# A change to a kernel

A Trainium2 kernel in raw Bass. Each change is traced through the code before it is run; then its result is given, and at the end why.

## The inputs

From the reference program:

~~~python
D_MODEL = 1024
BATCH = 1
SEQ = 256
DEPTH = 1
LRU_WIDTH = 512
LRU_BLOCKS = 8
LRU_BD = LRU_WIDTH // LRU_BLOCKS
LRU_C = 8.0
CONV_W = 4
DIFF_HEADS = 4
DIFF_HD = 64
DIFF_QBLK = 128
SWA_HEADS = 8
SWA_KV_HEADS = 2
SWA_GROUP = SWA_HEADS // SWA_KV_HEADS
SWA_HD = 64
WINDOW = 128
SWA_BLK = WINDOW
N_BRANCHES = 3
BRANCH_WIDTH = 512
REL_BUCKETS = 32
REL_MAX_DIST = 128
N_ATTN_HEADS = DIFF_HEADS + SWA_HEADS
N_EXPERTS = 32
TOP_K = 4
D_FF = 1024
SWIGLU_LIMIT = 7.0
SWIGLU_ALPHA = 1.702
MOE_BLK = 128
NORM_EPS = 1e-6
NEG_INF = -1e30
IN_SPLITS = (LRU_WIDTH, LRU_WIDTH,
             DIFF_HEADS * 2 * DIFF_HD, DIFF_HEADS * 2 * DIFF_HD, DIFF_HEADS * 2 * DIFF_HD,
             SWA_HEADS * SWA_HD, SWA_KV_HEADS * SWA_HD, SWA_KV_HEADS * SWA_HD,
             N_BRANCHES * D_MODEL)
IN_WIDTH = sum(IN_SPLITS)
MEM_LEN = 256
SSM_WIDTH = 512
SSM_GROUP = 16
SSM_GROUPS = SSM_WIDTH // SSM_GROUP
SSM_STATE = 64
DSA_HEADS = 8
DSA_HEAD_DIM = 64
IDX_HEADS = 4
IDX_DIM = 64
def setup_inputs(seed=0):
    out = dict(first_inputs(seed))
    for name, value in second_inputs(seed + 1).items():
        if name != "x":
            out[name + "_2"] = value
    return out
def setup_inputs(seed=0):
    import zlib
    import numpy as np
    out = dict(_drawn_inputs(seed))
    spreads = {}
    factors = {'norm_mix': 3.009,
     'lru_ba': 8.0,
     'lru_bx': 8.0,
     'diff_qnorm': 3.5,
     'diff_knorm': 8.0,
     'diff_subln': 3.221,
     'swa_qnorm': 6.079,
     'swa_knorm': 4.982,
     'swa_sinks': 5.72,
     'b1': 4.225,
     'b2': 5.015,
     'g_mem_2': 8.0,
     'lam_re_2': 200.0,
     'c_re_2': 175.616,
     'g_q_2': 30.292,
     'g_k_2': 28.281,
     'g_qm_2': 8.0,
     'g_km_2': 8.0,
     'b_expert_2': 34.092,
     'lam_im_2': 64.0,
     'log_dt_2': 64.0,
     'b_re_2': 64.0,
     'b_im_2': 64.0,
     'c_im_2': 64.0,
     'w_glu_2': 4.536,
     'g_ffn_2': 6.79,
     'b_group_2': 8.0}
    for name, (base, spread) in spreads.items():
        noise = np.random.default_rng([zlib.crc32(name.encode()), seed]).standard_normal(out[name].shape)
        drawn = base * np.exp(spread * noise) if base else spread * noise
        out[name] = jnp.asarray(drawn.astype(out[name].dtype))
    for name, factor in factors.items():
        out[name] = (out[name] * factor).astype(out[name].dtype)
    return out
~~~

## The kernel

This version passes the check below. Parts that the changes do not touch are left out, as marked.

~~~python
import math
from contextlib import ExitStack
import numpy as np
import concourse.bass as bass
from concourse import mybir
ALU = mybir.AluOpType
ACT = mybir.ActivationFunctionType
F32 = mybir.dt.float32
I32 = mybir.dt.int32
AX = mybir.AxisListType.X
NSLOT = 7
SLOT = 4096
NEG = -1.0e30
LOW = -3.0e38
NE = 32
# ... lines 16 to 21 left out
ALL = (0, 1, 2, 3, 4, 5, 6, 7)
# ... lines 23 to 44 left out
        self.e, self.sem, self.n, self.met = e, sem, 0, {}
    def wait_ge(self, sem, value):
        if self.met.get(id(sem), 0) < value:
            self.e.wait_ge(sem, value)
            self.met[id(sem)] = value
# ... lines 50 to 57 left out
    def mark(self):
        return (self.sem, self.n)
def bc(ap, axis, shape):
    return ap.unsqueeze(axis).to_broadcast(shape)
def kpn(w):
    return w.rearrange("(k p) n -> p k n", p=128)
# ... lines 64 to 72 left out
def build(nc, a, out, ctx):
    sem = lambda name: ctx.enter_context(nc.semaphore(name))
    s_pe, s_act, s_dve, s_pool = (sem(n) for n in ("s_pe", "s_act", "s_dve", "s_pool"))
# ... lines 76 to 78 left out
        sem(n) for n in ("s_rt", "s_b1", "s_b2", "s_pos", "s_ssm", "s_bc", "s_r2", "s_out"))
# ... lines 80 to 85 left out
    psum = ctx.enter_context(nc.psum_tensor("ps", [128, 4096], F32))
    banks = [psum[:, 512 * i:512 * i + 512] for i in range(8)]
    gd = nc.dram_tensor("bias_rows", (12, 384), F32).ap()
    pe, act, dve, pool, got, wts, slot, bank = (Marks(0) for _ in range(8))
    read = Marks((s_pe, 0))
    tables = (pe, act, dve, pool, got, wts, slot, bank, read)
    def A(off, *shape, part=None):
        n = int(np.prod(shape))
        return cut(ar[:, off:off + n] if part is None else ar[part[0]:part[1], off:off + n], shape)
    def RG_(i, off, *shape):
        n = int(np.prod(shape))
        return cut(ring[:, i * SLOT + off:i * SLOT + off + n], shape)
    def ps(*name):
        return banks[bank[name if len(name) > 1 else name[0]]]
# ... lines 100 to 104 left out
    XV, XNV, YV = A(X, 2, 1024), A(XN, 2, 1024), A(Y, 2, 1024)
    HV = A(HT, 8, 256)
    GM, GF = A(GMo, 1024), A(GFo, 1024)
    KMT, VM = A(KMTo, 4, 256), A(VMo, 2, 512)
    ident, j8, ones, iota, upper = (A(CST + 128 * i, 128) for i in range(5))
    VC = A(VCo, 128)
    CMB, RK, CO_, CNI = A(COL, 2, 32), A(COL + 64, 2, 32), A(COL + 128, 2, 32), A(COL + 192, 32)
# ... lines 112 to 120 left out
    A1, A2, cc, sp, spt, halfb = cols(8), cols(8), cols(8), cols(4), cols(4), cols(8)
# ... lines 122 to 126 left out
    FLG = [small[:, 100 + 2 * i:102 + 2 * i] for i in range(2)]
    rows, row_at = {}, [0]
# ... lines 129 to 141 left out
        rows[name] = row_at[0]
# ... lines 143 to 165 left out
    MEMT = A(Y, 8, 256)
# ... lines 167 to 177 stand in the diff
    CT, SEL = A(10256, 256, part=(0, 32)), A(10512, 2, 32)
    AT = [A(2048 * i, 8, 256) for i in range(2)]
    TMP = [[A(4096 + 768 * i + 256 * j, 256) for j in range(3)] for i in range(2)]
    B1P = A(6144, 2048, part=(0, 32))
    OD2, OM, OSS, QMT = A(6144, 4, 256), A(7168, 4, 256), A(8192, 4, 256), A(9216, 4, 256)
    PT_TMP = 6144
# ... lines 184 to 188 left out
    TAB = ring[:, 4 * SLOT:6 * SLOT].rearrange("p (j f n) -> p j f n", j=16, f=2)
# ... lines 190 to 202 left out
    MSK, RL, VAL, SCO = A(GMo + 960, 2, 256), A(8192, 4, 256), A(GMo + 1472, 256), A(GMo + 1728, 256)
    KD, KID = A(GMo + 1472, 2, 128), A(GMo + 1728, 2, 128)
    NJ = A(7168, 2048)
    W36, B36 = A(9216, 8, 36), A(9504, 36)
# ... lines 207 to 212 left out
    HALF = lambda h: slice(512 * h, 512 * h + 512)
    TB = lambda tb: slice(128 * tb, 128 * tb + 128)
    def fetcher(q, sems, done, tag=()):
        held, turn, count = [None] * NSLOT, {}, [0] * NSLOT
        def fetch(name, src, *shape, lane):
            k = turn.get(lane, 0)
            turn[lane] = k + 1
            i = lane[k % len(lane)]
            if held[i] is not None:
                q.wait_ge(done, pe[("free",) + held[i]])
            q.e.dma_start(RG_(i, 0, *shape), src).then_inc(sems[i], 16)
            count[i] += 16
            held[i] = tag + name
            slot[tag + name], wts[tag + name] = i, count[i]
        return fetch
    def sync(q):
        fetch = fetcher(q, s_w, s_pe)
# ... lines 230 to 237 left out
        for name, c0, n in (("xr", 0, 512), ("gr", 512, 512), ("dq", 1024, 512), ("dk", 1536, 512),
                            ("dv", 2048, 512), ("sq", 2560, 512), ("skv", 3072, 256)):
# ... lines 240 to 242 left out
        for n in (0, 2, 1):
            for h in range(2):
                fetch(("br", n, h), kpn(a["w_branch"][0, n])[:, :, HALF(h)], 4, 512, lane=d1)
        for h in range(2):
            fetch(("wo", 1, h), kpn(a["w_out"][0])[:, :, HALF(h)], 8, 512, lane=d1)
# ... lines 248 to 259 stand in the diff
            fetch((name,), w_in2[:, :, c0:c0 + n], 8, n, lane=d2)
# ... lines 261 to 263 left out
        for n in (2, 1, 0):
            for h in range(2):
                fetch(("up", n, h), kpn((a["w_up_ssm_2"], a["w_up_dsa_2"], a["w_up_mem_2"])[n][0])[:, :, HALF(h)],
                      4, 512, lane=d2)
# ... lines 268 to 279 stand in the diff
            q.e.dma_start(out[0, 128 * tb:128 * tb + 128, :], XV[:, tb, :]).then_inc(s_out, 16)
        q.wait_ge(s_out, 32)
    class Tensor:
        def __init__(self, t, sems, tag=()):
            self.t, self.sems, self.tag, self.held, self.turn = t, sems, tag, {}, {}
        def claim(self, *name, lane=ALL):
            name = name if len(name) > 1 else name[0]
            k = self.turn.get(lane, 0)
            self.turn[lane] = k + 1
            i = lane[k % len(lane)]
            if i in self.held:
                self.t.wait_ge(*read[self.held[i]])
            self.held[i] = name
            bank[name] = i
            return banks[i]
        def weights(self, *name):
            name = self.tag + name
            self.t.wait_ge(self.sems[slot[name]], wts[name])
            return slot[name]
        def free(self, *name):
            pe[("free",) + self.tag + name] = self.t.n
        def sums(self, o, pairs):
# ... lines 302 to 312 stand in the diff
        tensor_start(t, w)
# ... lines 314 to 319 left out
    def tensor_start(t, w):
# ... lines 321 to 328 left out
        def ada(p, h):
            i = w.weights("ada", p, h)
            W = RG_(i, 0, 8, 512)
# ... lines 332 to 384 left out
    def tensor_features(t, w, name, src=None):
        for k in range(8):
            b = w.claim(name, k)
            for tb in range(2):
                ins = t.e.transpose(b[:, TB(tb)], (XNV if src is None else src)[:, tb, TB(k)], ident)
            pe[name, k] = t(ins)
    def proj_f(t, w, name):
        W = RG_(w.weights(name), 0, 8, 512)
# ... lines 393 to 397 left out
        W = RG_(w.weights(name), 0, 8, n)
        for tb in range(2):
# ... lines 400 to 403 left out
        c, tb, half = i // 4, i // 2 % 2, i % 2
        if half == 0:
            w.claim("gate", blk, c, tb, lane=FILL)
        W = RG_(w.weights("gate", blk, c), 0, 8, 512)
# ... lines 408 to 495 left out
    def tensor_merge(t, w, blk, name, srcs, order):
        for n in order:
            t.wait_ge(s_dve, dve["branch", blk, n])
            for h in range(2):
                W = RG_(w.weights(name, n, h), 0, 4, 512)
# ... lines 501 to 507 left out
    def tensor_out(t, w, blk):
# ... lines 509 to 511 left out
        W = [RG_(w.weights("wo", blk, h), 0, 8, 512) for h in range(2)]
        for tb in range(2):
            for h in range(2):
                b = w.claim("wo", blk, tb, h)
                pe["wo", blk, tb, h] = w.sums(b[:, :], [(MT[:, k, TB(tb)], W[h][:, k, :]) for k in range(8)])
# ... lines 517 to 522 stand in the diff
        for tb in range(2):
            pe["rt", m, tb] = w.sums(b[:, 64 * tb:64 * tb + n], [(HV[:, k, TB(tb)], W[:, k, :]) for k in range(8)])
        for k in range(0, 8, 2):
# ... lines 526 to 532 stand in the diff
        w.sums(b[:, 0:32], [(upper, SEL[:, 0, :])])
        w.sums(b[:, 32:64], [(upper, SEL[:, 1, :]), (ones, SEL[:, 0, :])])
        pe["rk", m] = w.sums(b[:, 64:96], [(ones, SEL[:, 0, :]), (ones, SEL[:, 1, :])])
# ... lines 536 to 543 stand in the diff
            b = w.claim("hg", m, u, h, lane=lane)
            for k in range(4):
                pe["hg", m, u, h, k] = w.sums(b[:, TB(k)], [(XNV[:, tb, TB(4 * h + k)], SB[u % 2][:, tb, :])
# ... lines 547 to 556 stand in the diff
        tensor_features(t, w, "h2")
# ... lines 558 to 561 left out
        for tb in range(2):
# ... lines 563 to 566 left out
        for tb in range(2):
# ... lines 568 to 571 left out
        t.wait_ge(s_dve, dve["flag", 1])
# ... lines 573 to 629 stand in the diff
        tensor_features(t, w, "h3")
# ... lines 631 to 639 left out
        for i in range(2):
# ... lines 641 to 646 left out
            t.wait_ge(s_bc, got["bc"])
# ... lines 648 to 729 left out
        t.wait_ge(s_act, act["yg"])
        W = RG_(w.weights("glu"), 0, 4, 512)
# ... lines 732 to 737 left out
    def tensor_moe2(t, w):
        e = t.e
# ... lines 740 to 778 stand in the diff
    class Region:
        def __init__(self, q, m, sem_):
# ... lines 781 to 783 left out
            flag = FLG[m - 1][0:1, 0:1].bitcast(I32)
            q.wait_ge(s_dve, dve["flag", m])
# ... lines 786 to 790 left out
        def __exit__(self, *exc):
            if exc[0] is None:
                p_pe, p_act, p_dve, _ = past_sems[self.m - 1]
# ... lines 794 to 796 left out
    def sync_past1(q):
        p_pe, p_act, p_dve, p_w = past_sems[0]
# ... lines 799 to 806 left out
    def sync_past2(q):
        p_pe, p_act, p_dve, p_w = past_sems[1]
        with Region(q, 2, None) as r:
            fetch = fetcher(r, p_w, p_pe, ("past2",))
# ... lines 811 to 815 left out
    def down(t, w, m, x, nk, name):
        for h in range(2):
            W = RG_(w.weights(name, x, h), 0, nk, 512)
# ... lines 819 to 822 left out
    def tensor_past1(t):
        pe["end", 1] = t.n
# ... lines 825 to 831 stand in the diff
                for s in range(4):
                    W = RG_(w.weights("w1", x, s), 0, 8, 512)
                    for f in range(2):
                        b = w.claim("p1", x, 2 * s + f)
                        for par in range(2):
                            c0 = 256 * f + par
# ... lines 838 to 843 left out
                r.wait_ge(p_dve, dve["pa", 1, x])
                down(r, w, 1, x, 8, "w2")
            pe["past", 1] = r.n
    def tensor_past2(t):
        pe["end", 2] = t.n
        p_pe, p_act, p_dve, p_w = past_sems[1]
        with Region(t, 2, p_pe) as r:
            w = Tensor(r, p_w, ("past2",))
            for x in range(NE):
                for f in range(4):
                    W = [RG_(w.weights(nm, x), 0, 8, 512) for nm in ("w_gate_2", "w_up_2")]
# ... lines 855 to 860 left out
                r.wait_ge(p_dve, dve["pa", 2, x])
# ... lines 862 to 872 left out
    def vector_past1(q):
        dve["end", 1] = q.n
        p_pe, p_act, p_dve, p_w = past_sems[0]
        with Region(q, 1, p_dve) as v:
            for k in range(8):
                v.wait_ge(p_pe, pe["ph", k])
                n = v(v.own.tensor_copy(HV[:, k, :], ps("ph", k)[:, 0:256]))
                read["ph", k] = v.mark()
            dve["ph"] = n
            for x in range(NE):
                for f in range(8):
                    glu, lin, sg = TMP[f % 2]
# ... lines 885 to 897 left out
    def vector_past2(q):
        dve["end", 2] = q.n
        p_pe, p_act, p_dve, p_w = past_sems[1]
# ... lines 901 to 915 left out
    def scalar_past1(q):
        act["end", 1] = q.n
        p_pe, p_act, p_dve, p_w = past_sems[0]
        with Region(q, 1, p_act) as s:
            for x in range(NE):
                for f in range(8):
                    s.wait_ge(p_dve, dve["pglu", x, f])
# ... lines 923 to 926 left out
        p_pe, p_act, p_dve, p_w = past_sems[1]
# ... lines 928 to 944 left out
        for tb in range(2):
# ... lines 946 to 950 left out
        for tb in range(2):
# ... lines 952 to 963 left out
    def turned_v(v, name, dst, n, gain, after=None):
# ... lines 965 to 981 left out
        v(v.own.scalar_tensor_tensor(out=cc, in0=cc, scalar=1.0, in1=vcol("c", 0, 8), op0=ALU.add, op1=ALU.mult))
# ... lines 983 to 1033 left out
        for A_, nm, p in ((A1, "norm_mix", 0), (A2, "norm_ffn", 1)):
# ... lines 1035 to 1077 left out
        v(v.own.scalar_tensor_tensor(out=XR, in0=XR, scalar=1.0, in1=bc(sp, 2, [128, 4, 256]),
                                     op0=ALU.add, op1=ALU.mult))
        dve["rg"] = v.n
        v(v.own.scalar_tensor_tensor(out=XC, in0=IG, scalar=1.0, in1=XC, op0=ALU.add, op1=ALU.mult))
        v.wait_ge(s_act, act["aa"])
        v(v.own.tensor_tensor(IG, AA, AA, ALU.mult))
        dve["mult"] = v(v.own.scalar_tensor_tensor(out=XR, in0=IG, scalar=1.0, in1=XR, op0=ALU.add, op1=ALU.mult))
# ... lines 1085 to 1155 left out
        for tb in range(2):
# ... lines 1157 to 1179 left out
    def vector_ranks(v, m, cap):
        v(v.own.tensor_scalar(SEL, CMB, 0.0, None, ALU.not_equal))
        dve["sel", m] = v.n
        v.wait_ge(s_pe, pe["rk", m])
        b = ps("rk", m)
        rk = b[:, 0:64].rearrange("p (b n) -> p b n", b=2)
        v(v.own.tensor_scalar(CO_, rk, float(cap), None, ALU.is_ge))
        v(v.own.tensor_tensor(CO_, CO_, CMB, ALU.mult))
        v(v.own.scalar_tensor_tensor(out=RK, in0=rk, scalar=1.0, in1=SEL, op0=ALU.add, op1=ALU.mult))
        v(v.own.tensor_scalar(RK, RK, -1.0, None, ALU.add))
        if m == 1:
            v(v.own.tensor_copy(CNI.bitcast(I32), b[:, 64:96]))
        F = FLG[m - 1]
        v(v.own.tensor_reduce(F[:, 0:1], b[:, 64:96], AX, ALU.max))
# ... lines 1194 to 1218 stand in the diff
        v(v.own.reciprocal(rx, ssx))
        dve["xn2"] = scaled_rows(v, XNV, XV, rx)
# ... lines 1221 to 1227 left out
        for tb in range(2):
            v(v.own.max(TOP[:, tb, :], E[:, tb, :]))
        dve["nm", 1] = v(v.own.tensor_scalar(NM, TOP[:, :, 0], -1.0, None, ALU.mult))
        v(v.own.memset(TOP[:, :, 4:8], LOW))
        for tb in range(2):
# ... lines 1233 to 1235 left out
        v(v.own.tensor_tensor(CMB, CMB, E2[:, :, 0:32], ALU.mult))
        v(v.own.tensor_reduce(SM, CMB, AX, ALU.add))
# ... lines 1238 to 1244 stand in the diff
        for tb in range(2):
            for h in range(2):
                v.wait_ge(s_pe, pe["y0", tb, h])
# ... lines 1248 to 1275 stand in the diff
        v(v.own.tensor_scalar(k, k, MAGIC, None, ALU.add))
# ... lines 1277 to 1280 left out
    def vector_dense2(v):
        for tb in range(2):
# ... lines 1283 to 1305 left out
        own = KD
        v(v.own.tensor_tensor(own, PR.rearrange("p (b q) -> p b q", b=2), bc(ident, 1, [128, 2, 128]), ALU.mult))
        v(v.own.tensor_reduce(POS, own, AX, ALU.add))
        for tb in range(2):
# ... lines 1310 to 1360 left out
        w1, w2 = (NJ[:, 896 * i:896 * i + 896].rearrange("p (b h w) -> p b h w", b=2, w=32) for i in range(2))
# ... lines 1362 to 1430 left out
        for c in range(4):
# ... lines 1432 to 1447 left out
            C, S = TAB[:, js, 0, :], TAB[:, js, 1, :]
# ... lines 1449 to 1460 left out
        for tb in range(2):
# ... lines 1462 to 1466 left out
    def vector_moe2(v):
# ... lines 1468 to 1480 left out
        for tb in range(2):
            v(v.own.max(T8[:, tb, :], E16[:, tb, :]))
        dve["nm", 2] = v(v.own.tensor_scalar(NM, T8[:, :, 0], -1.0, None, ALU.mult))
        v(v.own.memset(T8[:, :, 1:8], LOW))
        for tb in range(2):
# ... lines 1486 to 1492 left out
        for tb in range(2):
            v(v.own.max(T8[:, tb, :], E40[:, tb, :]))
        v.wait_ge(s_act, act["gg"])
        dve["nm", 3] = v(v.own.tensor_scalar(NM, T8[:, :, 0], -1.0, None, ALU.mult))
        v(v.own.reciprocal(GG, GS2))
        v(v.own.memset(T8[:, :, 2:8], LOW))
        for tb in range(2):
# ... lines 1500 to 1503 left out
        v(v.own.tensor_reduce(GS2, EX, AX, ALU.add))
# ... lines 1505 to 1529 stand in the diff
        scalar_moe1(s)
# ... lines 1531 to 1538 left out
        for tb in range(2):
            n = s(s.own.activation(junk[:, tb, :], src[:, tb, :], ACT.Square, accum_out=ss[:, tb:tb + 1]))
        act["sq", name] = n
    def scalar_start(s):
# ... lines 1543 to 1554 left out
        for name, src, n in vecs:
            width = 64 if name in ("dqn", "dkn", "sqn", "skn") else 128
            for o in range(0, 128, width):
                e.dma_start(VR[rows[name]:rows[name] + n, o:o + width], src).then_inc(s_vr, 16)
# ... lines 1559 to 1562 left out
        for W, nm in ((WA, "lru_wa"), (WX, "lru_wx")):
            for hf in range(2):
                r = slice(64 * hf, 64 * hf + 64)
                e.dma_start(W[r, :, r], a[nm][0].rearrange("(c h) i j -> h i c j", h=2)[hf]).then_inc(s_wa, 16)
# ... lines 1567 to 1570 left out
        e.dma_start(WR1, kpn(a["w_router"][0])).then_inc(s_rt, 16)
# ... lines 1572 to 1579 left out
        s(s.own.activation(spt, spt, ACT.Exp, scale=-1.0))
# ... lines 1581 to 1598 left out
        for tb in range(2):
# ... lines 1600 to 1604 left out
        c, tb = g // 2, g % 2
# ... lines 1606 to 1634 left out
    def scalar_dense1(s):
# ... lines 1636 to 1655 left out
        for tb in range(2):
# ... lines 1657 to 1681 left out
        for tb in range(2):
# ... lines 1683 to 1691 left out
            k += 16
# ... lines 1693 to 1708 stand in the diff
            if u > 1:
                s.wait_ge(s_pe, l1(u - 2))
# ... lines 1711 to 1714 left out
    def scalar_moe1(s):
        scalar_again(s, 1)
        s.e.dma_start(B1R, a["b1"][0]).then_inc(s_b1, 16)
        s.wait_ge(s_dve, dve["nm", 1])
# ... lines 1719 to 1753 stand in the diff
            s.wait_ge(s_dve, dve["x2", tb])
            n = s(s.own.activation(XNV[:, tb, :], XV[:, tb, :], ACT.Square, accum_out=ssx[:, tb:tb + 1]))
# ... lines 1756 to 1765 left out
        for C, nm in ((CR, "c_re_2"), (CI, "c_im_2")):
# ... lines 1767 to 1792 left out
        for tb in range(2):
# ... lines 1794 to 1832 left out
        e.dma_start(W36[:, :, 0:4], kpn(a["w_group_2"][0])).then_inc(s_r2, 16)
        e.dma_start(W36[:, :, 4:36], kpn(a["w_expert_2"][0])).then_inc(s_r2, 16)
# ... lines 1835 to 1842 left out
        for f in range(4):
            s.wait_ge(s_pe, pe["glu", f])
            n = s(s.own.activation(SGT[:, f, :], ps("glu", f)[:, 0:256], ACT.Sigmoid))
# ... lines 1846 to 1848 left out
        for tb in range(2):
# ... lines 1850 to 1853 left out
    def scalar_moe2(s):
        scalar_again(s, 2)
        s.wait_ge(s_dve, dve["nm", 2])
        for tb in range(2):
# ... lines 1858 to 1860 left out
        s.wait_ge(s_dve, dve["nm", 3])
        for tb in range(2):
            n = s(s.own.activation(EX[:, tb, :], E40[:, tb, 0:32], ACT.Exp, bias=NM[:, tb:tb + 1]))
# ... lines 1864 to 1875 stand in the diff
                s.wait_ge(s_pe, pe["l2_2", u - 2, 1])
            act["at2", u] = s(s.own.activation(ATB[u % 2][:, 0:4, :],
# ... lines 1878 to 1887 stand in the diff
# ... lines 1888 to 1896 left out
        while n < 256:
            c0, s0, c1, s1 = (TAB[:, :, f, k:k + 1] for k in (n - 1, 1) for f in range(2))
# ... lines 1899 to 1921 left out
    block = ctx.enter_context(nc.Block())
# ... lines 1923 to 1978 left out
~~~

## The check

Each version is built for the chip and then run in the instruction-level simulator with its race detector on. The run must end, and the outputs must be finite and agree with the reference within bounds. A version can fail by a data race, a semaphore race, a deadlock, NaN or inf, wrong values, a read of memory that it has not written, or a refusal by the build. The simulator fills memory that was never written with NaN and refuses most reads of bytes that still belong to an earlier tile.

## Change 1, to the kernel above

~~~diff
--- before.py
+++ after.py
@@ -167,11 +167,12 @@
     OTMP = [A(HT + 512 * i, 512) for i in range(2)]
     HGB = [A(1024 * i, 8, 128) for i in range(2)]
     ATB = [A(2048 + 1024 * i, 8, 128) for i in range(2)]
-    ACB, YGB = A(4096, 4, 256), A(5120, 1024)
-    SB = [A(6144 + 256 * i, 2, 128) for i in range(2)]
-    SWB = A(6656, 2, 128)
-    SWT = [A(6912 + 256 * i, 256) for i in range(2)]
-    TM = [A(7424 + 768 * i, 768) for i in range(2)]
+    ACB, YG_ = A(4096, 4, 256), [A(5120 + 1024 * i, 1024) for i in range(2)]
+    SB = [A(7168 + 256 * i, 2, 128) for i in range(2)]
+    SWB = A(7680, 2, 2, 128)
+    SWT = [A(8192 + 512 * i, 2, 256) for i in range(2)]
+    TM = [A(9216 + 768 * i, 768) for i in range(2)]
+    AC2 = A(4096, 512)
     B1R = A(HT, 2048, part=(0, 32))
     L, E, E2 = A(10000, 2, 32), A(10064, 2, 40), A(10144, 2, 40)
     TOP, NM, SM = A(10224, 2, 8), A(10240, 2), A(10242, 2)
@@ -248,12 +249,13 @@
         q.wait_ge(s_pe, pe["br", 1, 1, 1])
         q.wait_ge(s_dve, dve["od"])
         for u in range(NE):
-            w1, w2 = kpn(a["w1"][0, u]), kpn(a["w2"][0, u])
-            for j in range(2):
-                for h in range(2):
-                    fetch(("w1", u, j, h), w1[:, :, HALF(2 * h + j)], 8, 512, lane=(0, 1, 2, 3, 4, 5, 6))
-            for h in range(2):
-                fetch(("w2", u, h), w2[:, :, HALF(h)], 8, 512, lane=(0, 1, 2, 3, 4, 5, 6))
+            w1, w2 = a["w1"][0, u], a["w2"][0, u]
+            for c in range(4):
+                fetch(("w1", u, c), w1[256 * c:256 * c + 256, :].rearrange("(p r) n -> p r n", r=2), 2, 2048,
+                      lane=ALL[:7])
+            for g in range(2):
+                fetch(("w2", u, g), w2[512 * g:512 * g + 512, :].rearrange("(s p r) n -> p s r n", s=2, r=2),
+                      2, 2, 1024, lane=ALL[:7])
         sync_past1(q)
         d2 = (0, 1, 2)
         for name, c0, n in (("u", 0, 512), ("q2", 512, 512), ("kqi", 1024, 452), ("qm", 1476, 512)):
@@ -268,12 +270,11 @@
         for h in range(2):
             fetch(("wo", 2, h), kpn(a["w_out_2"][0])[:, :, HALF(h)], 8, 512, lane=d2)
         q.wait_ge(s_pe, pe["up", 0, 1, 1])
-        for u in range(NE // 2):
-            for nm in ("w_gate_2", "w_up_2"):
-                for i in range(2):
-                    fetch((nm, u, i), kpn(a[nm][0, 2 * u + i]), 8, 512, lane=(3, 4, 5, 6, 0, 1, 2))
-            for i in range(2):
-                fetch(("w_down_2", u, i), kpn(a["w_down_2"][0, 2 * u + i]), 4, 1024, lane=(3, 4, 5, 6, 0, 1, 2))
+        for u in range(NE // 4):
+            for nm, r in (("w_gate_2", 8), ("w_up_2", 8), ("w_down_2", 4)):
+                for i in range(4):
+                    fetch((nm, u, i), a[nm][0, 4 * u + i].rearrange("(p r) n -> p r n", r=r), r, SLOT // r,
+                          lane=(3, 4, 5, 6, 0, 1, 2))
         sync_past2(q)
         for tb in range(2):
             q.wait_ge(s_dve, dve["out", tb])
@@ -302,11 +303,10 @@
             for i, (l, r) in enumerate(pairs):
                 ins = self.t.e.matmul(o, l, r, start=(i == 0), stop=(i == len(pairs) - 1))
             return self.t(ins)
-        def halves(self, outs, pairs):
-            n = len(pairs[0])
-            for i in range(n):
-                for h in range(2):
-                    ins = self.t.e.matmul(outs[h], pairs[h][i][0], pairs[h][i][1], start=(i == 0), stop=(i == n - 1))
+        def quarters(self, b, steps):
+            for k, four in enumerate(steps):
+                for i, (l, r) in enumerate(four):
+                    ins = self.t.e.matmul(b[32 * i:32 * i + 32, :], l, r, start=(k == 0), stop=(k == len(steps) - 1))
             return ins
     def tensor(t):
         w = Tensor(t, s_w)
@@ -517,6 +517,16 @@
                 if tb == 1:
                     w.free("wo", blk, h)
     TL1, TL2, HL, YL = (4, 5, 6), (3, 4, 5), (0, 1, 2), (6, 7)
+    flag = lambda u: CNI.bitcast(I32)[0:1, u:u + 1]
+    def either(q, u, limit, body):
+        n, met = q.n, dict(q.met)
+        count = q.e.value_load(flag(u))
+        with q.e.If(count > limit):
+            body()
+        q.met = met
+        with q.e.Else():
+            q.e.wait_ge(q.sem, n)
+            q.e.nop().then_inc(q.sem, q.n - n)
     def tensor_route(t, w, m, W, n, cap):
         b = w.claim("rt", m)
         t.wait_ge((s_rt, s_r2)[m - 1], got["rt", m])
@@ -526,7 +536,7 @@
             b = w.claim("rows", m, k)
             for i in range(2):
                 for tb in range(2):
-                    ins = t.e.transpose(b[:, TB(2 * i + tb)], HV[:, k + i, TB(tb)], ident)
+                    ins = t.e.transpose(b[:, TB(2 * tb + i)], HV[:, k + i, TB(tb)], ident)
             pe["rows", m, k] = t(ins)
         t.wait_ge(s_dve, dve["sel", m])
         b = w.claim("rk", m)
@@ -536,8 +546,9 @@
     def gather(t, w, m, u, lane):
         b = w.claim("swt", m, u, lane=lane)
         t.wait_ge(s_dve, dve["sel", m, u])
-        for tb in range(2):
-            ins = t.e.transpose(b[:, TB(tb)], SWB[:, tb, :], ident)
+        for i in range(2 if m == 1 else 1):
+            for tb in range(2):
+                ins = t.e.transpose(b[:, TB(2 * i + tb)], SWB[:, i, tb, :], ident)
         pe["swt", m, u] = t(ins)
         t.wait_ge(s_act, act["rows", m])
         for h in range(2):
@@ -547,10 +558,14 @@
                                                            for tb in range(2)])
     def spread(t, w, m, u, lane):
         t.wait_ge(s_act, act["yg", m, u])
-        for tb in range(2):
-            for h in range(2):
-                b = w.claim("sp", m, u, tb, h, lane=lane)
-                pe["sp", m, u, tb, h] = w.sums(b[:, :], [(SWT[u % 2][:, TB(tb)], YGB[:, HALF(h)])])
+        def block(i):
+            for tb in range(2):
+                for h in range(2):
+                    b = w.claim("sp", m, u, i, tb, h, lane=lane)
+                    pe["sp", m, u, i, tb, h] = w.sums(b[:, :], [(SWT[u % 2][:, i, TB(tb)], YG_[i][:, HALF(h)])])
+        block(0)
+        if m == 1:
+            either(t, u, 64, lambda: block(1))
     def tensor_moe1(t, w):
         e = t.e
         t.wait_ge(s_dve, dve["xn2"])
@@ -573,57 +588,71 @@
         t.wait_ge(s_b1, 16)
         gather(t, w, 1, 0, TL1)
         for u in range(NE):
-            flag = CNI.bitcast(I32)[0:1, u:u + 1]
             HG, AT_ = HGB[u % 2], ATB[u % 2]
-            pick = ident[0:32, u:u + 1].to_broadcast([32, 64])
+            pick = ident[0:32, u:u + 1].to_broadcast([32, 32])
             t.wait_ge(s_act, act["hg", 1, u])
-            for j in range(2):
-                W = [RG_(w.weights("w1", u, j, h), 0, 8, 512) for h in range(2)]
-                for blk in range(2):
-                    b = w.claim("l1", u, j, blk, lane=(2 * j + blk,))
-                    terms = lambda: w.halves([b[64 * h:64 * h + 64, :] for h in range(2)],
-                                             [[(pick, B1R[:, HALF(2 * h + j)])] +
-                                              [(HG[:, k, 64 * blk:64 * blk + 64], W[h][:, k, :]) for k in range(8)]
-                                              for h in range(2)])
-                    if blk == 0:
-                        pe["l1", u, j, 0] = t(terms())
-                    else:
-                        pe["l1", u, j, 1] = tensor_wide(t, flag, terms)
-                for h in range(2):
-                    w.free("w1", u, j, h)
-            def turn_act(j):
-                t.wait_ge(s_dve, dve["ac", u, j, 1])
-                b = w.claim("at", u, j, lane=TL1)
-                for blk in range(2):
-                    for i in range(2):
-                        ins = e.transpose(b[:, TB(2 * blk + i)], ACB[:, 2 * j + blk, TB(i)], ident)
-                pe["at", u, j] = t(ins)
-            turn_act(0)
+            def layer1(b, n, arrive):
+                W = []
+                steps = [[(pick, B1R[:, HALF(s)]) for s in range(4)]]
+                for c in range(4):
+                    W.append(RG_(slot["w1", u, c], 0, 2, 2048))
+                    steps += [[(HG[:, 2 * c + r, 32 * n:32 * n + 32], W[c][:, r, HALF(s)]) for s in range(4)]
+                              for r in range(2)]
+                for k, four in enumerate(steps):
+                    if arrive and k % 2:
+                        w.weights("w1", u, k // 2)
+                    for s, (l, r) in enumerate(four):
+                        ins = e.matmul(b[32 * s:32 * s + 32, :], l, r, start=(k == 0), stop=(k == 8))
+                return ins
+            def layer2(b, n, arrive):
+                for s in range(4):
+                    if arrive and s % 2 == 0:
+                        w.weights("w2", u, s // 2)
+                    W = RG_(slot["w2", u, s // 2], 0, 2, 2, 1024)
+                    for h in range(2):
+                        for r in range(2):
+                            ins = e.matmul(b[64 * h + 32 * r:64 * h + 32 * r + 32, :],
+                                           AT_[:, 2 * s + r, 32 * n:32 * n + 32], W[:, s % 2, r, HALF(h)],
+                                           start=(s == 0), stop=(s == 3))
+                return ins
+            def more(layer, b):
+                count = e.value_load(flag(u))
+                with e.If(count > 32):
+                    with e.If(count > 64):
+                        layer(b[1], 2, False)
+                        with e.If(count > 96):
+                            layer(b[2], 3, False)
+                    layer(b[0], 1, False).then_inc(s_pe, 1)
+                with e.Else():
+                    e.wait_ge(s_pe, t.n)
+                    e.nop().then_inc(s_pe, 1)
+                t.n += 1
+                return t.n
+            pe["l1", u, 0] = t(layer1(w.claim("l1", u, 0, lane=(0,)), 0, True))
+            pe["l1x", u] = more(layer1, [w.claim("l1", u, n, lane=(n,)) for n in (1, 2, 3)])
+            for c in range(4):
+                w.free("w1", u, c)
             if u > 0:
                 spread(t, w, 1, u - 1, TL1)
-            turn_act(1)
+            def turn_act(k, passes):
+                b = w.claim("at", u, k, lane=TL1)
+                t.wait_ge(s_dve, dve["ac", u, passes[-1]])
+                for i, n in enumerate(passes):
+                    for r in range(2):
+                        ins = e.transpose(b[:, TB(2 * i + r)], ACB[:, n, TB(r)], ident)
+                pe["at", u, k] = t(ins)
+            turn_act(0, (0,))
             if u + 1 < NE:
                 gather(t, w, 1, u + 1, TL1)
-            W = [RG_(w.weights("w2", u, h), 0, 8, 512) for h in range(2)]
-            t.wait_ge(s_act, act["at", u, 1])
-            for blk in range(2):
-                b = w.claim("l2", u, blk, lane=(7,) if blk == 0 else (3,))
-                terms = lambda: w.halves([b[64 * h:64 * h + 64, :] for h in range(2)],
-                                         [[(AT_[:, k, 64 * blk:64 * blk + 64], W[h][:, k, :]) for k in range(8)]
-                                          for h in range(2)])
-                pe["l2", u, blk] = t(terms()) if blk == 0 else tensor_wide(t, flag, terms)
-            for h in range(2):
-                w.free("w2", u, h)
+            turn_act(1, (1,))
+            turn_act(2, (2, 3))
+            t.wait_ge(s_act, act["at", u, 0])
+            pe["l2", u, 0] = t(layer2(w.claim("l2", u, 0, lane=(7,)), 0, True))
+            t.wait_ge(s_act, act["at", u, 2])
+            pe["l2x", u] = more(layer2, [w.claim("l2", u, n, lane=(n,)) for n in (1, 2, 3)])
+            for g in range(2):
+                w.free("w2", u, g)
         spread(t, w, 1, NE - 1, TL1)
-    def tensor_wide(t, flag, terms):
-        count = t.e.value_load(flag)
-        with t.e.If(count > 64):
-            terms().then_inc(s_pe, 1)
-        with t.e.Else():
-            t.e.wait_ge(s_pe, t.n)
-            t.e.nop().then_inc(s_pe, 1)
-        t.n += 1
-        return t.n
     def tensor_dense2(t, w):
         e = t.e
         t.wait_ge(s_dve, dve["xn3"])
@@ -740,39 +769,37 @@
         t.wait_ge(s_dve, dve["xn4"])
         tensor_features(t, w, "h4")
         t.wait_ge(s_dve, dve["h4"])
-        tensor_route(t, w, 2, W36, 36, 64)
+        tensor_route(t, w, 2, W36, 36, 32)
         gather(t, w, 2, 0, TL2)
-        for u in range(NE // 2):
+        for u in range(NE // 4):
             HG, AT_ = HGB[u % 2], ATB[u % 2]
+            rows = [slice(32 * i, 32 * i + 32) for i in range(4)]
             t.wait_ge(s_act, act["hg", 2, u])
             for nm in ("w_gate_2", "w_up_2"):
-                W = [RG_(w.weights(nm, u, i), 0, 8, 512) for i in range(2)]
+                W = [RG_(w.weights(nm, u, i), 0, 8, 512) for i in range(4)]
                 b = w.claim(nm, u, lane=HL)
-                pe[nm, u] = t(w.halves([b[64 * i:64 * i + 64, :] for i in range(2)],
-                                       [[(HG[:, k, 64 * i:64 * i + 64], W[i][:, k, :]) for k in range(8)]
-                                        for i in range(2)]))
-                for i in range(2):
+                pe[nm, u] = t(w.quarters(b, [[(HG[:, r, rows[i]], W[i][:, r, :]) for i in range(4)]
+                                             for r in range(8)]))
+                for i in range(4):
                     w.free(nm, u, i)
             if u > 0:
                 spread(t, w, 2, u - 1, TL2)
-            if u + 1 < NE // 2:
+            if u + 1 < NE // 4:
                 gather(t, w, 2, u + 1, TL2)
             t.wait_ge(s_dve, dve["ac2", u])
             b = w.claim("at2", u, lane=TL2)
-            ac = ACB[:, 0:2, :].rearrange("p a b -> p (a b)")
-            for f in range(4):
-                ins = e.transpose(b[:, TB(f)], ac[:, TB(f)], ident)
+            for r in range(4):
+                ins = e.transpose(b[:, TB(r)], AC2[:, TB(r)], ident)
             pe["at2", u] = t(ins)
-            W = [RG_(w.weights("w_down_2", u, i), 0, 4, 1024) for i in range(2)]
+            W = [RG_(w.weights("w_down_2", u, i), 0, 4, 1024) for i in range(4)]
             t.wait_ge(s_act, act["at2", u])
             for h in range(2):
                 b = w.claim("l2_2", u, h, lane=YL)
-                pe["l2_2", u, h] = t(w.halves([b[64 * i:64 * i + 64, :] for i in range(2)],
-                                              [[(AT_[:, k, 64 * i:64 * i + 64], W[i][:, k, HALF(h)])
-                                                for k in range(4)] for i in range(2)]))
-            for i in range(2):
+                pe["l2_2", u, h] = t(w.quarters(b, [[(AT_[:, r, rows[i]], W[i][:, r, HALF(h)]) for i in range(4)]
+                                                    for r in range(4)]))
+            for i in range(4):
                 w.free("w_down_2", u, i)
-        spread(t, w, 2, NE // 2 - 1, TL2)
+        spread(t, w, 2, NE // 4 - 1, TL2)
     def settle(q, m):
         for s, table in ((s_pe, pe), (s_act, act), (s_dve, dve)):
             q.wait_ge(s, table["end", m])
@@ -825,7 +852,12 @@
         p_pe, p_act, p_dve, p_w = past_sems[0]
         with Region(t, 1, p_pe) as r:
             w = Tensor(r, p_w, ("past1",))
-            tensor_features(r, w, "ph")
+            for k in range(8):
+                b = w.claim("ph", k)
+                for tb in range(2):
+                    rows = XNV[:, tb, 256 * (k // 2):256 * (k // 2) + 256].rearrange("p (r q) -> p q r", r=2)
+                    ins = r.e.transpose(b[:, TB(tb)], rows[:, 64 * (k % 2):64 * (k % 2) + 64, :], ident)
+                pe["ph", k] = r(ins)
             r.wait_ge(p_dve, dve["ph"])
             r.wait_ge(s_pb, 16)
             for x in range(NE):
@@ -1194,25 +1226,38 @@
         read["rk", m] = v.mark()
         v(v.own.tensor_scalar(F[:, 1:2], F[:, 0:1], float(cap), None, ALU.is_gt))
         dve["flag", m] = v(v.own.tensor_copy(F[:, 0:1].bitcast(I32), F[:, 1:2]))
-    def vector_select(v, m, u, parts):
+    def vector_select(v, m, u):
         if u > 1:
             v.wait_ge(s_pe, pe["hg", m, u - 2, 1, 3])
         if u > 0:
             v.wait_ge(s_pe, pe["swt", m, u - 1])
-        for tb in range(2):
-            for x, c0, n in parts:
-                v(v.own.tensor_scalar(SB[u % 2][:, tb, c0:c0 + n], iota[:, 0:n], RK[:, tb, x:x + 1], None,
-                                      ALU.is_equal))
-                k = v(v.own.tensor_scalar(SWB[:, tb, c0:c0 + n], iota[:, 0:n], RK[:, tb, x:x + 1],
-                                          CMB[:, tb, x:x + 1], ALU.is_equal, ALU.mult))
+        if m == 1:
+            v(v.own.tensor_tensor(SB[u % 2], bc(iota, 1, [128, 2, 128]), RK[:, :, u:u + 1].to_broadcast([128, 2, 128]),
+                                  ALU.is_equal))
+            for i in range(2):
+                for tb in range(2):
+                    twice = bc(SB[u % 2][:, tb, 64 * i:64 * i + 64].rearrange("p (n s) -> p n s", n=2), 2,
+                               [128, 2, 2, 32])
+                    k = v(v.own.tensor_scalar(SWB[:, i, tb, :].rearrange("p (n d s) -> p n d s", n=2, d=2), twice,
+                                              CMB[:, tb, u:u + 1], None, ALU.mult))
+        else:
+            four = [z[:, :, 4 * u:4 * u + 4].unsqueeze(3).to_broadcast([128, 2, 4, 32]) for z in (RK, CMB)]
+            S = SB[u % 2].rearrange("p b (x s) -> p b x s", x=4)
+            v(v.own.tensor_tensor(S, iota[:, 0:32].unsqueeze(1).unsqueeze(1).to_broadcast([128, 2, 4, 32]), four[0],
+                                  ALU.is_equal))
+            k = v(v.own.tensor_tensor(SWB[:, 0].rearrange("p b (x s) -> p b x s", x=4), S, four[1], ALU.mult))
         dve["sel", m, u] = k
     def vector_spread(v, m, u):
-        for tb in range(2):
-            for h in range(2):
-                v.wait_ge(s_pe, pe["sp", m, u, tb, h])
-                o = YV[:, tb, HALF(h)]
-                v(v.own.tensor_tensor(o, ps("sp", m, u, tb, h)[:, :], o, ALU.add))
-                read["sp", m, u, tb, h] = v.mark()
+        def block(i):
+            for tb in range(2):
+                for h in range(2):
+                    v.wait_ge(s_pe, pe["sp", m, u, i, tb, h])
+                    o = YV[:, tb, HALF(h)]
+                    v(v.own.tensor_tensor(o, ps("sp", m, u, i, tb, h)[:, :], o, ALU.add))
+                    read["sp", m, u, i, tb, h] = v.mark()
+        block(0)
+        if m == 1:
+            either(v, u, 64, lambda: block(1))
     def vector_moe1(v):
         v.wait_ge(s_act, act["sq", "x1"])
         mean_root(v, ssx, 1024.0, "x1")
@@ -1238,7 +1283,7 @@
         v(v.own.reciprocal(SM, SM))
         dve["cmb", 1] = v(v.own.tensor_tensor(CMB, CMB, bc(SM, 2, [128, 2, 32]), ALU.mult))
         vector_ranks(v, 1, 128)
-        vector_select(v, 1, 0, [(0, 0, 128)])
+        vector_select(v, 1, 0)
         v.wait_ge(s_pe, pe["ct"])
         dve["ct"] = v(v.own.tensor_copy(CT, ps("ct")[0:32, 0:256]))
         read["ct"] = v.mark()
@@ -1248,28 +1293,29 @@
                 v(v.own.tensor_copy(YV[:, tb, HALF(h)], ps("y0", tb, h)[:, :]))
                 read["y0", tb, h] = v.mark()
         v.wait_ge(s_act, act["rows", 1])
-        for i in (1, 3):
+        for i in (1, 2, 3):
             dve_n = v(v.own.memset(banks[i][:, :], 0.0))
         dve["banks"] = dve_n
         for u in range(NE):
-            for j in range(2):
-                for blk in range(2):
-                    M = TM[blk]
-                    glu, lin, sg = (M[:, 256 * i:256 * i + 256] for i in range(3))
-                    b = ps("l1", u, j, blk)
-                    v.wait_ge(s_pe, pe["l1", u, j, blk])
-                    dve["glu", u, j, blk] = v(v.own.tensor_scalar(glu, b[:, 0:512:2], 7.0, None, ALU.min))
-                    v(v.own.tensor_scalar(lin, b[:, 1:512:2], 7.0, -7.0, ALU.min, ALU.max))
-                    read["l1", u, j, blk] = v.mark()
-                    v(v.own.scalar_tensor_tensor(out=lin, in0=lin, scalar=1.0, in1=glu, op0=ALU.add, op1=ALU.mult))
-                    v.wait_ge(s_act, act["sg", u, j, blk])
-                    if u > 0:
-                        v.wait_ge(s_pe, pe["at", u - 1, j])
-                    dve["ac", u, j, blk] = v(v.own.tensor_tensor(ACB[:, 2 * j + blk, :], lin, sg, ALU.mult))
-            if u > 0:
-                vector_spread(v, 1, u - 1)
-            if u + 1 < NE:
-                vector_select(v, 1, u + 1, [(u + 1, 0, 128)])
+            for n in range(4):
+                M = TM[n % 2]
+                glu, lin, sg = (M[:, 256 * i:256 * i + 256] for i in range(3))
+                b = ps("l1", u, n)
+                v.wait_ge(s_pe, pe["l1", u, 0] if n == 0 else pe["l1x", u])
+                dve["glu", u, n] = v(v.own.tensor_scalar(glu, b[:, 0:512:2], 7.0, None, ALU.min))
+                v(v.own.tensor_scalar(lin, b[:, 1:512:2], 7.0, -7.0, ALU.min, ALU.max))
+                read["l1", u, n] = v.mark()
+                v(v.own.scalar_tensor_tensor(out=lin, in0=lin, scalar=1.0, in1=glu, op0=ALU.add, op1=ALU.mult))
+                v.wait_ge(s_act, act["sg", u, n])
+                if u > 0:
+                    v.wait_ge(s_pe, pe["at", u - 1, (0, 1, 2, 2)[n]])
+                o = ACB[:, n, :].rearrange("p (r q) -> p q r", r=2)
+                dve["ac", u, n] = v(v.own.tensor_tensor(o, lin.rearrange("p (q r) -> p q r", r=2),
+                                                        sg.rearrange("p (q r) -> p q r", r=2), ALU.mult))
+                if n == 0 and u > 0:
+                    vector_spread(v, 1, u - 1)
+                if n == 0 and u + 1 < NE:
+                    vector_select(v, 1, u + 1)
         vector_spread(v, 1, NE - 1)
     def vector_angles(v, ang, k):
         v(v.own.tensor_scalar(k, ang, 1.0 / TWO_PI, None, ALU.mult))
@@ -1505,25 +1551,26 @@
         v(v.own.reciprocal(GS2, GS2))
         v(v.own.tensor_tensor(GS2, GS2, GG, ALU.mult))
         dve["cmb", 2] = v(v.own.tensor_tensor(CMB, EX, bc(GS2, 2, [128, 2, 32]), ALU.mult))
-        vector_ranks(v, 2, 64)
-        parts = lambda u: [(2 * u, 0, 64), (2 * u + 1, 64, 64)]
-        vector_select(v, 2, 0, parts(0))
+        vector_ranks(v, 2, 32)
+        vector_select(v, 2, 0)
         v(v.own.memset(YV, 0.0))
-        for u in range(NE // 2):
-            sg, ac = TM[0][:, 0:512], ACB[:, 0:2, :].rearrange("p a b -> p (a b)")
+        for u in range(NE // 4):
+            sg = TM[0][:, 0:512]
             v.wait_ge(s_act, act["sg2", u])
             v(v.own.tensor_tensor(sg, ps("w_gate_2", u)[:, :], sg, ALU.mult))
             read["w_gate_2", u] = v.mark()
+            if u + 1 < NE // 4:
+                vector_select(v, 2, u + 1)
             v.wait_ge(s_pe, pe["w_up_2", u])
             if u > 0:
                 v.wait_ge(s_pe, pe["at2", u - 1])
-            dve["ac2", u] = v(v.own.tensor_tensor(ac, ps("w_up_2", u)[:, :], sg, ALU.mult))
+            dve["ac2", u] = v(v.own.tensor_tensor(
+                AC2.rearrange("p (r q) -> p q r", r=4), ps("w_up_2", u).rearrange("p (q r) -> p q r", r=4),
+                sg.rearrange("p (q r) -> p q r", r=4), ALU.mult))
             read["w_up_2", u] = v.mark()
             if u > 0:
                 vector_spread(v, 2, u - 1)
-            if u + 1 < NE // 2:
-                vector_select(v, 2, u + 1, parts(u + 1))
-        vector_spread(v, 2, NE // 2 - 1)
+        vector_spread(v, 2, NE // 4 - 1)
     def scalar(s):
         scalar_start(s)
         scalar_dense1(s)
@@ -1693,16 +1740,23 @@
         got["pos"] = k
     def scalar_again(s, m):
         for k in range(0, 8, 2):
+            b = ps("rows", m, k)
             s.wait_ge(s_pe, pe["rows", m, k])
-            n = s(s.own.activation(XNV[:, :, TB(k).start:TB(k).start + 256].rearrange("p b (i d) -> p i b d", i=2),
-                                   ps("rows", m, k)[:, :].rearrange("p (i b d) -> p i b d", i=2, b=2), ACT.Copy))
+            if m == 1:
+                o = XNV[:, :, 128 * k:128 * k + 256].rearrange("p b (r q) -> p b q r", r=2)
+                n = s(s.own.activation(o, b.rearrange("p (b q r) -> p b q r", b=2, r=2), ACT.Copy))
+            else:
+                o = XNV.rearrange("p b (r q) -> p b q r", r=8)[:, :, 16 * k:16 * k + 32, :]
+                n = s(s.own.activation(o, b.rearrange("p (b q r) -> p b q r", b=2, r=8), ACT.Copy))
             read["rows", m, k] = s.mark()
         act["rows", m] = n
     def scalar_gather(s, m, u, l1):
         s.wait_ge(s_pe, pe["swt", m, u])
+        n = 3 - m
         if u > 1:
-            s.wait_ge(s_pe, pe["sp", m, u - 2, 1, 1])
-        s(s.own.activation(SWT[u % 2], ps("swt", m, u)[:, 0:256], ACT.Copy))
+            s.wait_ge(s_pe, pe["sp", m, u - 2, n - 1, 1, 1])
+        s(s.own.activation(SWT[u % 2][:, 0:n, :], ps("swt", m, u)[:, 0:256 * n].rearrange("p (i q) -> p i q", i=n),
+                           ACT.Copy))
         read["swt", m, u] = s.mark()
         for h in range(2):
             s.wait_ge(s_pe, pe["hg", m, u, h, 3])
@@ -1719,35 +1773,38 @@
         for tb in range(2):
             n = s(s.own.activation(CMB[:, tb, :], E[:, tb, 0:32], ACT.Exp, bias=NM[:, tb:tb + 1]))
         act["cmb", 1] = n
-        l1 = lambda u: pe["l1", u, 1, 1]
+        l1 = lambda u: pe["l1x", u]
         scalar_gather(s, 1, 0, l1)
         for u in range(NE):
-            for j in range(2):
-                for blk in range(2):
-                    s.wait_ge(s_dve, dve["glu", u, j, blk])
-                    act["sg", u, j, blk] = s(s.own.activation(TM[blk][:, 512:768], TM[blk][:, 0:256], ACT.Sigmoid,
-                                                              scale=1.702))
-            for j in range(2):
-                s.wait_ge(s_pe, pe["at", u, j])
-                if u > 1:
-                    s.wait_ge(s_pe, pe["l2", u - 2, 1])
-                for blk in range(2):
-                    o = ATB[u % 2].rearrange("p (h j i) s -> p j i h s", h=2, j=2)[:, j, :, :, 64 * blk:64 * blk + 64]
-                    n = s(s.own.activation(o, ps("at", u, j)[:, 256 * blk:256 * blk + 256].rearrange(
-                        "p (i h s) -> p i h s", i=2, h=2), ACT.Copy))
-                read["at", u, j] = s.mark()
-                act["at", u, j] = n
+            for n in range(4):
+                M = TM[n % 2]
+                s.wait_ge(s_dve, dve["glu", u, n])
+                act["sg", u, n] = s(s.own.activation(M[:, 512:768], M[:, 0:256], ACT.Sigmoid, scale=1.702))
+                if n == 0:
+                    turned_act(s, u, 0, (0,))
             if u + 1 < NE:
                 scalar_gather(s, 1, u + 1, l1)
+            turned_act(s, u, 1, (1,))
+            turned_act(s, u, 2, (2, 3))
             if u > 0:
-                s.wait_ge(s_pe, pe["sp", 1, u - 1, 1, 1])
-            for blk in range(2):
-                s.wait_ge(s_pe, pe["l2", u, blk])
+                s.wait_ge(s_pe, pe["sp", 1, u - 1, 1, 1, 1])
+            for n in range(4):
+                s.wait_ge(s_pe, pe["l2", u, 0] if n == 0 else pe["l2x", u])
                 for h in range(2):
-                    n = s(s.own.activation(YGB[64 * blk:64 * blk + 64, HALF(h)],
-                                           ps("l2", u, blk)[64 * h:64 * h + 64, :], ACT.Copy))
-                read["l2", u, blk] = s.mark()
-            act["yg", 1, u] = n
+                    k = s(s.own.activation(YG_[n // 2][64 * (n % 2):64 * (n % 2) + 64, HALF(h)],
+                                           ps("l2", u, n)[64 * h:64 * h + 64, :], ACT.Copy))
+                read["l2", u, n] = s.mark()
+            act["yg", 1, u] = k
+    def turned_act(s, u, k, passes):
+        s.wait_ge(s_pe, pe["at", u, k])
+        if u > 1:
+            s.wait_ge(s_pe, pe["l2x", u - 2])
+        for i, n in enumerate(passes):
+            o = ATB[u % 2].rearrange("p (s r) n -> p r s n", s=4)[:, :, :, 32 * n:32 * n + 32]
+            m = s(s.own.activation(o, ps("at", u, k)[:, 256 * i:256 * i + 256].rearrange(
+                "p (r s n) -> p r s n", r=2, s=4), ACT.Copy))
+        read["at", u, k] = s.mark()
+        act["at", u, k] = m
     def scalar_dense2(s):
         e = s.e
         for tb in range(2):
@@ -1864,12 +1921,12 @@
         act["ex"] = n
         l1 = lambda u: pe["w_up_2", u]
         scalar_gather(s, 2, 0, l1)
-        for u in range(NE // 2):
+        for u in range(NE // 4):
             s.wait_ge(s_pe, pe["w_gate_2", u])
             if u > 0:
                 s.wait_ge(s_dve, dve["ac2", u - 1])
             act["sg2", u] = s(s.own.activation(TM[0][:, 0:512], ps("w_gate_2", u)[:, :], ACT.Sigmoid))
-            if u + 1 < NE // 2:
+            if u + 1 < NE // 4:
                 scalar_gather(s, 2, u + 1, l1)
             s.wait_ge(s_pe, pe["at2", u])
             if u > 1:
@@ -1878,10 +1935,10 @@
                                                ps("at2", u)[:, :].rearrange("p (f s) -> p f s", f=4), ACT.Copy))
             read["at2", u] = s.mark()
             if u > 0:
-                s.wait_ge(s_pe, pe["sp", 2, u - 1, 1, 1])
+                s.wait_ge(s_pe, pe["sp", 2, u - 1, 0, 1, 1])
             for h in range(2):
                 s.wait_ge(s_pe, pe["l2_2", u, h])
-                n = s(s.own.activation(YGB[:, HALF(h)], ps("l2_2", u, h)[:, :], ACT.Copy))
+                n = s(s.own.activation(YG_[0][:, HALF(h)], ps("l2_2", u, h)[:, :], ACT.Copy))
                 read["l2_2", u, h] = s.mark()
             act["yg", 2, u] = n
     def gpsimd(g):
~~~

### Trace

1. Hunks in order.
- Arena: `YG_` 5120–7168, `SB` 7168–7680, `SWB` 7680–8192, `SWT` 8192–9216, `TM` 9216–10752, `AC2` 4096–4608.
- sync: w1 comes as four row chunks, w2 as two, and moe2 weights as four experts a trip.
- `halves` gives way to `quarters`; `flag` and `either` are new.
- `tensor_route` rows, `gather` and `spread`: new column order, two blocks for m == 1.
- moe1 on tensor: four passes of 32 slots on banks 0–3 and 7,1,2,3, with nested Ifs replacing `tensor_wide`.
- moe2: 8 trips, cap 32. past1: a 3-D transpose operand.
- vector and scalar: matching select, spread, activation and copies; bank 2 is now zeroed too.

2. Arena. `TM[1]` is 9984–10752, over `L`, `E`, `E2`, `TOP`, `NM`, `SM`, `CT` (10256–10512) and `SEL` (10512–10576). Is any of these live when u=0, n=1 writes `TM[1]`? E is read by the exp before `act["cmb", 1]`. SEL is read by the `rk` matmuls, and vector waits on `pe["rk", m]`. CT is read by the y0 matmuls, and `v.wait_ge(s_pe, pe["y0", tb, h])` precedes the loop. No reader remains. In moe2 `TM[0]` covers `W36` and `B36` (9216–9540). Its first write follows `pe["w_gate_2", 0]`, which follows the gather and therefore the router. The places of the b2 tile and the arena's end are in lines left out.

3. Slots. A w1 chunk is 2·2048 = 4096, a w2 chunk 2·2·1024 = 4096, gate 8·512 and down 4·1024: each fills one slot. In `layer1`, k=1 waits for chunk 0, k=3 for 1, k=5 for 2 and k=7 for 3, each before its first use. `layer2` waits at s=0 and s=2. Later passes reuse these outside any conditional wait, and `w.free` follows `more`.

4. Row order, m == 1. The bank holds, per tb, feature 128k+f at column f. The copy sends f = 2q+r to column 128k+128r+q. With k=2c, block 2c+r holds feature 256c+2p+r, as the `(p r)` weight view does. For m == 2, f = 8q'+r goes to column 128r+16k+q', so block r holds 8p+r. Both match the loads. past1 undoes the first with `p (r q) -> p q r`: 64 q by 2 r from 64·(k%2) gives 128k+2q+r, which is natural order.

5. Layer 1 of moe1. Quadrant s holds hidden columns 512s onward for 32 slots, with bias `HALF(s)`. Even and odd columns give 256 products, feature 256s+m. `ACB` stores m=2q+r at 128r+q; its transpose has column 32s+slot; `turned_act` puts it at block 2s+r. w2's view gives row 512g+256s'+2p+r, the same feature. `layer2` leaves partial r in quadrant 64h+32r. YG row 64(n%2)+32r+slot takes it, and `SWB` duplicates weights over d=2, so spread adds the partials. The slot is 64i+32n+s on both sides.

6. Accumulation flags. Four groups are open in one bank. The Trainium skill's PSUM page limits the clear of a starting matmul to the bank times the quadrants it writes, and each output here is one 32-row quadrant. No group clears another's bits.

7. Skipped passes. Banks 1–3 are read whatever the count. The memset makes them finite at first; later they hold older layer results. Slots beyond the count have zero columns in `SB` and `SWB`, so stale finite rows add zero. The line where tensor waits on `dve["banks"]` is not printed.

8. `more`. Claims sit in the argument list, outside the If, so their waits always run. With count 100 the order is passes 2, 3, then 1 with the increment. The TensorE page says matmuls complete in program order, so one increment covers all. The Else waits for `t.n` and adds 1. Both paths reach the same count.

9. `either`. Does the Else path drop a bank wait? Block 1 makes four claims on banks 4,5,6 straight after block 0's four. Its first three replace block 0 sums and the fourth its own first. Those are read by vector before its n; vector's Else waits `q.sem >= n` and adds 4, so the next claim's `read` mark still implies block 0 was read. On tensor, Else waits for block 0's matmuls before its +4, so ACT's wait on `sp ... 1,1,1` covers them. Both engines test the same CNI value, written before `dve["flag", 1]`. `q.met = met` discards waits made only inside the If.

10. Progress, u=1. Tensor: l1, l1x, spread(0), at0, gather(2), at1, at2, l2, l2x. Vector: ac 0, spread(0), select(2), then n=1..3. ACT: sg0, at0, sg1..3, gather(2), at1, at2, yg. at0 needs only ac 0 and vector's reads of the spread banks. sg1 needs vector past select(2), which needs `swt 1` and `hg 0`, both done. hg1 reuses at0's bank, which ACT reads before sg1. at1 reuses swt's, read in gather(2), which waits on nothing later. No cycle. u=0 omits the spread; u=31 omits the gather and ends with the last spread.

11. Reuse. `ACB` waits on `at u-1` through (0,1,2,2); `ATB` on `l2x u-2`; `HGB` on `l1x`; `SWT` on `sp u-2`; `YG_` on `sp u-1,1,1,1`; `SB` on `hg u-2`; `SWB` on `swt u-1`. `TM[n%2]` is reused only after `ac n`, which waits on `sg n`.

12. moe2. Partition 32i+slot; `AC2` keeps feature 4q+r at 128r+q, and down rows are 4p+r. SWB's `(x s)` matches YG rows. `at2` is awaited before `AC2` is rewritten. Ranks of 32 or more set the flag and go to `past2` through `CO_`, as ranks of 64 did; HV is untouched in natural order.

13. Operands. Selects use three free dims at most, within the three 3-D patterns that the Trainium skill gives for two-input vector instructions. The past1 transpose takes a [128,64,2] operand against a 128-column output. It has 128 elements per partition; whether the builder insists on two dims is not shown by any printed line.

14. Weighing. No race, cycle or mislabelled index was found. The riskiest new access is `TM[1]` over `CT` and `SEL`, closed by the `pe["y0", tb, h]` and `pe["rk", m]` waits. The residual doubts are the transpose operand and unseen arena neighbours. The forecast is that the version passes.

Verdict before the run: it passes the check (chance of passing: 73 in 100).

### Result

The version was refused by the build.

~~~text
AssertionError: matmul: the stationary operand (lhsT) lowers to [[24400, 128], [1, 64], [128, 2]], which must be a [K, M] pattern with exactly one free dimension (got 3 dims including the partition dim); slice or rearrange lhsT so its free dims merge (the compiler back end: "RHS AP can only have one free dimension")
  line 1983, in build: @block.tensor
  line 1985, in _: tensor(Queue(e, s_pe))
  line 316, in tensor: tensor_past1(t)
  line 859, in tensor_past1: ins = r.e.transpose(b[:, TB(tb)], rows[:, 64 * (k % 2):64 * (k % 2) + 64, :], ident)
~~~

## Trying a fix

The message's traceback ends in `tensor_past1`. There `rows` views 256 columns of `XNV` as `p (r q) -> p q r`, and the slice takes 64 q by 2 r. With q at step 1 and r at step 128, that is the refused `[[24400, 128], [1, 64], [128, 2]]`. A transpose takes its input as `lhsT`, which may have one free dimension, so step 13's doubt was justified. The change set it off with the new `ph` loop, needed because `scalar_again` now stores pairs apart. One repair is to supply naturally ordered columns in one free dimension, since the past1 weights likely keep their old view. Two transposes of 64 columns would not do: their rows must interleave over partitions. So vector first unscrambles `XNV` into arena 0 to 2048, held by `AT[0]`, idle until x=0 is computed. The other printed stationary operands have one free dimension.

~~~diff
--- before.py
+++ after.py
@@ -174,4 +174,5 @@
     TM = [A(9216 + 768 * i, 768) for i in range(2)]
     AC2 = A(4096, 512)
+    PHNAT = A(0, 2, 1024)
     B1R = A(HT, 2048, part=(0, 32))
     L, E, E2 = A(10000, 2, 32), A(10064, 2, 40), A(10144, 2, 40)
@@ -853,10 +854,6 @@
         with Region(t, 1, p_pe) as r:
             w = Tensor(r, p_w, ("past1",))
-            for k in range(8):
-                b = w.claim("ph", k)
-                for tb in range(2):
-                    rows = XNV[:, tb, 256 * (k // 2):256 * (k // 2) + 256].rearrange("p (r q) -> p q r", r=2)
-                    ins = r.e.transpose(b[:, TB(tb)], rows[:, 64 * (k % 2):64 * (k % 2) + 64, :], ident)
-                pe["ph", k] = r(ins)
+            r.wait_ge(p_dve, dve["phnat"])
+            tensor_features(r, w, "ph", PHNAT)
             r.wait_ge(p_dve, dve["ph"])
             r.wait_ge(s_pb, 16)
@@ -907,4 +904,8 @@
         p_pe, p_act, p_dve, p_w = past_sems[0]
         with Region(q, 1, p_dve) as v:
+            for tb in range(2):
+                dve["phnat"] = v(v.own.tensor_copy(
+                    PHNAT[:, tb, :].rearrange("p (c q r) -> p c q r", c=4, r=2),
+                    XNV[:, tb, :].rearrange("p (c r q) -> p c q r", c=4, r=2)))
             for k in range(8):
                 v.wait_ge(p_pe, pe["ph", k])
~~~

`tensor_features` now transposes plain 128-column slices, so the refused pattern is gone. Column 256c+128r+q goes to 256c+2q+r, which is natural order. Vector has already waited for the last spread, hence for every reader of `HGB`, and it waits for all eight `ph` marks before writing `AT[0]`. The risks are two extra increments of `p_dve`, should a left-out line count them, and a second fault elsewhere in the large change that the refusal hid. Passing is somewhat likelier than not. Chance of passing: 66 in 100.

The patched version was refused by the build.

~~~text
AssertionError: phnat
  line 1977, in build: program(Queue(Dry(), s_))
  line 974, in vector: vector_past1(v)
  line 907, in vector_past1: dve["phnat"] = v(v.own.tensor_copy(
  line 32, in __setitem__: assert (key not in self) if self.dry else (self[key] == value), key
~~~

### A second try, on top of the first

The run shows that the first try's patch fell short in its bookkeeping; its cause is not refuted, because the build stopped in the dry walk, before `@block.tensor` met the transpose. The message names the key `phnat`, from `vector_past1`, where the patch assigned `dve["phnat"]` in a loop over tb. In the dry walk `__setitem__` asserts that a key is not yet in the table. The assignment for tb=0 enters it, and that for tb=1 finds it there. The later walk would object too, since the two copies have different counts. One repair is to record one mark, that of the last copy. Printed loops do this by keeping the count in a plain name, as `dve_n` does, and storing it once afterwards. The tensor queue's wait then covers both copies.

~~~diff
--- before.py
+++ after.py
@@ -905,7 +905,8 @@
         with Region(q, 1, p_dve) as v:
             for tb in range(2):
-                dve["phnat"] = v(v.own.tensor_copy(
+                n = v(v.own.tensor_copy(
                     PHNAT[:, tb, :].rearrange("p (c q r) -> p c q r", c=4, r=2),
                     XNV[:, tb, :].rearrange("p (c r q) -> p c q r", c=4, r=2)))
+            dve["phnat"] = n
             for k in range(8):
                 v.wait_ge(p_pe, pe["ph", k])
~~~

The key is now stored once per walk, with the count of the second copy, so the assertion holds in both walks and the wait covers both halves of `PHNAT`. No instruction changes against the first try. The original dry walk must have finished, since its refusal came from `block.tensor`. What remains is a count of `p_dve` in a left-out line, or a fault in moe1 or moe2 that no build has yet reached. Passing is somewhat likelier than not. Chance of passing: 68 in 100.

The patched version passed the check.

The run confirms the repair in the check; the patched version was not run on a chip. The patch cures the fault: `PHNAT` makes every `ph` operand a plain slice, and the past path stays. It gives up the start of those transposes before vector's two copies. The first try's "likely" on the past1 weights was a guess at left-out lines. The lines that write `AT[0]` are left out as well, so its claim that the arena under `PHNAT` is idle until x=0 is computed also rests on them. The pass does not show whether the past1 path ran.

## Why change 1 failed

The rule comes from the build's message: the stationary operand of a matmul must have exactly one free dimension, and a transpose passes its data as that operand. Two free dims that both have a count above 1 merge only where the outer step equals the inner step times the inner count. Before the change `tensor_features(r, w, "ph")` protected these lines, since each operand was `XNV[:, tb, TB(k)]`, one run of 128 at step 1.

The first try showed a second rule, from the table's own assertion: in the dry walk a key may be stored only once, so a loop that stores on every turn has to use a different key on each turn; where one key serves the whole loop, the last count can be stored after it ends.

On a chip. The build refuses this version, so no program exists and nothing reaches a chip.

The trace in hindsight. Step 13 stopped short. It wrote the operand down as [128,64,2], counted 128 elements per partition, and left the builder's view open. The element count is not the question; the number of free dims after merging is. The other tensor-engine transposes printed in the change pass a merged run as their data, such as `HV[:, k + i, TB(tb)]`, `SWB[:, i, tb, :]` and `ACB[:, n, TB(r)]`. The odd one out deserved more weight for that reason.

Step 4 rightly found that this transpose would give natural order, but did not ask whether the pattern was legal. Step 14 kept the operand as a residual doubt, ranked `TM[1]` above it, and forecast a pass that the build refused. The patched version keeps the order that step 4 derived and produces it by a vector copy into `PHNAT`.

To carry over. When a change feeds a tensor-engine transpose or a stationary operand from a rearranged view, write out its [step, count] pairs and merge them: by the build's message, exactly one free dim must remain. If two remain, and slices of one free dim each would not do because their rows must interleave over partitions, the reordering has to happen elsewhere, as the vector copy into `PHNAT` does.
